# A change to a kernel

A Trainium2 kernel in raw Bass. Each change is traced through the code before it is run; then its result is given, and at the end why.

## The inputs

From the reference program:

~~~python
D_MODEL = 1024
BATCH = 1
SEQ = 2048
DEPTH = 1
N_MIXERS = 2
NORM_EPS = 1e-6
GLA_HEADS = 4
GLA_DK = D_MODEL // 2
GLA_DV = D_MODEL
GLA_DK_HEAD = GLA_DK // GLA_HEADS
GLA_DV_HEAD = GLA_DV // GLA_HEADS
GLA_RANK = 16
GLA_TAU = 16.0
GLA_CHUNK = 64
GLA_IN = 2 * GLA_DK + GLA_DV + GLA_RANK + GLA_DV
DSW_HEADS = 16
DSW_HEAD_DIM = D_MODEL // DSW_HEADS
DSW_WIDTH = DSW_HEADS * DSW_HEAD_DIM
DSW_GROUPS = ((128, 1), (512, 4), (2048, 16))
N_GROUPS = len(DSW_GROUPS)
DSW_IN = N_GROUPS * 3 * DSW_WIDTH + DSW_WIDTH
REL_BUCKETS = 32
REL_MAX_DIST = 2048
D_MIX = D_MODEL
M_HEADS = 4
M_DH = 96
M_W = M_HEADS * M_DH
M_CHUNK = 64
M_CONV = 4
A_HEADS = 6
A_KV = 2
A_DH = 64
A_W = A_HEADS * A_DH
A_KVW = A_KV * A_DH
WINDOW = 128
S_HEADS = 4
S_DH = 64
S_W = S_HEADS * S_DH
S_BLOCK = 128
EPS = 1e-6
SPLITS = (M_W, M_W, M_HEADS, M_HEADS, M_W,
          A_W, A_KVW, A_KVW, A_W,
          S_W, S_W, S_W, S_W)
N_IN = int(sum(SPLITS))
_drawn_inputs = setup_inputs
def setup_inputs(seed=0):
    out = dict(first_inputs(seed))
    for name, value in second_inputs(seed + 1).items():
        if name != "x":
            out[name + "_2"] = value
    return out
def setup_inputs(seed=0):
    import zlib
    import numpy as np
    out = dict(_drawn_inputs(seed))
    spreads = {}
    factors = {'g_post_2': 4.102,
     'm_conv_b_2': 6.072,
     'm_b_i_2': 64.0,
     'm_b_f_2': 24.224,
     'm_norm_g_2': 5.266,
     'm_skip_2': 8.0,
     'a_sinks_2': 25.303}
    for name, (base, spread) in spreads.items():
        noise = np.random.default_rng([zlib.crc32(name.encode()), seed]).standard_normal(out[name].shape)
        drawn = base * np.exp(spread * noise) if base else spread * noise
        out[name] = __import__('jax').numpy.asarray(drawn.astype(out[name].dtype))
    for name, factor in factors.items():
        out[name] = (out[name] * factor).astype(out[name].dtype)
    return out
~~~

## The kernel

This version passes the check below. Parts that the changes do not touch are left out, as marked.

~~~python
from contextlib import ExitStack
import concourse.bass as bass
from concourse import mybir
ALU = mybir.AluOpType
ACT = mybir.ActivationFunctionType
AX = mybir.AxisListType
F32 = mybir.dt.float32
BF16 = mybir.dt.bfloat16
U32 = mybir.dt.uint32
P = 128
S = 2048
D = 1024
T = 128
NT = S // T
KB = D // P
EPS = 1e-6
# ... lines 17 to 20 left out
CH = 64
# ... lines 22 to 24 left out
GA = 32
# ... lines 26 to 28 left out
    def __init__(self, eng, sem, base):
        self.eng, self.sem, self.base, self.n = eng, sem, base, 0
# ... lines 31 to 34 left out
def phase_semaphores(nc, ctx, prefix):
    held = []
    def sem(name):
        held.append(nc.alloc_semaphore(prefix + name))
        return held[-1]
# ... lines 40 to 44 left out
def gla_phase(nc, x, c, ada_w, ada_b, ada_b_cols, norm_g, w_in, w_alpha, b_alpha, norm_h, w_out, final_g, x1,
              w_all, h_hi, h_lo, mod, all_in, w_2, c_2_row, w_mod_t, b_mod_2, g_pre_2, w2_hi, w2_lo):
    with ExitStack() as ctx:
        def sb(name, shape, dt=F32):
            return ctx.enter_context(nc.sbuf_tensor("g_" + name, shape, dt))
        sem = phase_semaphores(nc, ctx, "g_")
# ... lines 51 to 54 left out
        wo_hi, wo_lo = wo_hl[:, 0], wo_hl[:, 1]
# ... lines 56 to 62 left out
        used = [0]
        def carve(n):
            at = used[0]
            used[0] += n
            assert used[0] <= NS * GIN
            return arena[:, at:at + n]
# ... lines 69 to 92 left out
        cols = sb("cols", [P, 200])
# ... lines 94 to 104 left out
        bal_col, eps_col, one_col = cols[:, 64:68], cols[:, 68:69], cols[:, 69:70]
# ... lines 106 to 112 left out
        O, KV = [O0, O1], [KV0, KV1]
# ... lines 114 to 122 left out
        q_in = [sem(f"q_in{n}") for n in range(KB)]
        ring_in = [sem(f"ring_in{n}") for n in range(8)]
        x_in = [sem(f"x_in{n}") for n in range(2)]
# ... lines 126 to 146 left out
        def slot(j):
            return piece[:, j % 2 * W2P:(j % 2 + 1) * W2P]
# ... lines 149 to 160 left out
            def wait(name, v):
                if not (isinstance(v, int) and v <= 0):
                    sp.wait_ge(s[name], v)
# ... lines 164 to 309 left out
            def wait(name, v):
                if not (isinstance(v, int) and v <= 0):
                    act.wait_ge(s[name], v)
# ... lines 313 to 469 left out
        def _(dve):
            def wait(name, v):
                if not (isinstance(v, int) and v <= 0):
                    dve.wait_ge(s[name], v)
# ... lines 474 to 653 left out
            def gate_sums(half):
                for g in range(half * KB, (half + 1) * KB):
                    kb, _, at = gate_item(g)
                    dve.wait_ge(ring_in[at], 16 * gate_turn(g))
# ... lines 658 to 706 left out
        def _(pe):
            def wait(name, v):
                if not (isinstance(v, int) and v <= 0):
                    pe.wait_ge(s[name], v)
# ... lines 711 to 724 left out
            pe.wait_ge(s["consts_ready"], 1)
# ... lines 726 to 730 left out
            def sum_modulation():
                for n in range(16):
                    pe.wait_ge(s["mod_acc"], KB * (n // 8 + 1))
                    ins = pe.matmul(KV0[:, n:n + 1], acc[:, n * P:(n + 1) * P], ones[:, 0:1], start=(n == 0), stop=(n == 15),
                                    skip_group_check=True)
# ... lines 736 to 769 left out
            def low_rank():
                cs = slice(A0, A0 + GA)
                for half in range(2):
                    for l, r in ((wi_hi, h_hi), (wi_hi, h_lo), (wi_lo, h_hi)):
                        for j in range(4):
                            kb = 4 * half + j
                            ins = pe.matmul(A[j * GA:(j + 1) * GA, 0:T], l[:, kb, cs], r[:, kb, :],
                                            start=(half == 0 and l is wi_hi and r is h_hi), stop=(half == 1 and l is wi_lo),
                                            skip_group_check=True, tile_position=(0, j * GA))
                ins.then_inc(s["glr_done"], 1)
            def tile(i, par, first=False, last=False):
# ... lines 781 to 820 left out
                for h in range(GH):
                    keys, queries = slice(h * T, h * T + CH), slice(h * T + CH, (h + 1) * T)
# ... lines 823 to 862 left out
MH, MD = 4, 96
MW = MH * MD
MB = MW // P
PIECES = [(h, b) for h in range(MH) for b in range(h * MD // P, ((h + 1) * MD - 1) // P + 1)]
TAPS = 4
AH, AKV, AD = 6, 2, 64
AG = AH // AKV
AW = AH * AD
WINDOW = 128
SH, SD = 4, 64
SW = SH * SD
FROW = 32
PARTS = [("i", MH), ("pad", FROW - MH), ("f", MH), ("u", MW), ("mz", MW), ("aq", AW), ("ak", AKV * AD), ("mv", MW),
         ("av", AKV * AD), ("az", AW), ("sq", SW), ("sk", SW), ("sz", SW), ("sv", SW)]
C0 = {n: sum(w for _, w in PARTS[:k]) for k, (n, _) in enumerate(PARTS)}
NIN = sum(w for _, w in PARTS)
W2_GROUPS = (C0["mz"], MW, AW + AKV * AD, MW + AKV * AD, AW, 2 * SW, 2 * SW)
assert sum(W2_GROUPS) == NIN
W2 = NIN + D + FROW - MH
# ... lines 882 to 885 left out
N_SIDE = N_W2 + N_MOD
assert N_SIDE == PER_TILE * (NT - 2)
# ... lines 888 to 894 stand in the diff
        w_hi, w_lo = (w_all[:, n * KB * NIN:(n + 1) * KB * NIN].rearrange("p (k n) -> p k n", k=KB) for n in range(2))
        SIZE = 23800
        arena = sb("arena", [P, SIZE])
        used = [0]
        def carve(n, dt=F32):
            at = used[0]
            used[0] += n if dt == F32 else n // 2
            assert used[0] <= SIZE, used[0]
            v = arena[:, at:used[0]]
            return v if dt == F32 else v.bitcast(dt)
# ... lines 905 to 908 left out
        u_sb = carve3(MB, T + TAPS - 1)
        cv, ec, cu, skc = (carve3(MB, T) for _ in range(4))
        ct = ec
        va, vw = carve3(MH, MD + 1), carve3(MH, MD + 1)
        qT, kT, k_tok = carve3(MH, T), carve3(MH, T), carve3(MH, MD)
        dx = carve3(MH, T)
# ... lines 915 to 921 stand in the diff
        av = carve(AKV * AD)
        av_hl = carve(2 * 3 * AKV * AD, BF16).rearrange("p (v s n) -> p v s n", v=2, s=3)
        sc = carve3(AH, 2 * T)
        ya = carve(AG * T)
        ya_hl = carve(2 * AG * T, BF16).rearrange("p (s n) -> p s n", s=2)
        sqk, sv = carve(2 * SW), carve(SW)
        sqk_hl = carve(4 * SW, BF16).rearrange("p (s n) -> p s n", s=2)
        rows = carve(10 * T)[0:MH, :].rearrange("p (n t) -> p n t", n=10)
# ... lines 930 to 943 left out
        cols = sb("cols", [P, 176])
        at = [0]
# ... lines 946 to 950 left out
        eps_col, one_col, floor_col, ssx, lnx, rsx = (col(1) for _ in range(6))
# ... lines 952 to 968 left out
        sem = phase_semaphores(nc, ctx, "m_")
        s = {n: sem(n) for n in names}
        x_in = [sem(f"x_in{n}") for n in range(2)]
# ... lines 972 to 980 left out
            def wait(name, v):
                if not (isinstance(v, int) and v <= 0):
                    eng.wait_ge(s[name], v)
# ... lines 984 to 988 left out
        def _(sp):
# ... lines 990 to 992 left out
            for n, (h, b) in enumerate(PIECES):
                at, end = max(h * MD, b * P), min((h + 1) * MD, (b + 1) * P)
                for dst, src in ((wq_sb, wq), (wk_sb, wk)):
                    small.append((dst[at - b * P:end - b * P, n, :], src[h, at - h * MD:end - h * MD, :]))
            assert len(small) == SMALL
# ... lines 998 to 1007 stand in the diff
            def tile(i, par, half, first, last):
                if not last:
                    wait("xn_done", i)
                    sp.dma_start(xs[:, 1 - par, :], x1[(i + 1) * T:(i + 2) * T, :]).then_inc(x_in[1 - par], 16)
                if first:
                    sp.dma_start(gate_d.rearrange("(b p) -> p b", p=P), mod[:, 16:24], allow_slow_non_contiguous=True)\
# ... lines 1014 to 1017 left out
                for g in range(2):
                    ps = slice(g * SD, (g + 1) * SD)
                    for v in range(2):
                        dst = sq_d[bass.ds(i * SD, SD), :].rearrange("r (v b g t) -> r v b g t", v=2, b=2, g=2)
                        sp.dma_start(dst[:, v, :, g, :], sqk_hl[ps, v, 0:SW].rearrange("p (b t) -> p b t", b=2))\
                          .then_inc(s["sq_out"], 16)
                        dst = sk_d[bass.ds(i * P + v * SD, SD), :].rearrange("r (b g t) -> r b g t", b=2, g=2)
                        sp.dma_start(dst[:, :, g, :], sqk_hl[ps, v, SW:2 * SW].rearrange("p (b t) -> p b t", b=2))\
                          .then_inc(s["sk_out"], 16)
                if not first:
# ... lines 1028 to 1039 stand in the diff
            sp.wait_ge(s["gate_out"], 16)
        @block.gpsimd
        def _(pool):
            wait = waiter(pool)
            n_pre = [0]
            def pre(ins):
                n_pre[0] += 1
                ins.then_inc(s["pool_pre"], 1)
                pool.wait_ge(s["pool_pre"], n_pre[0])
# ... lines 1049 to 1055 left out
            pre(pool.affine_select(out=ident[:], in_=ident[:], compare_op=ALU.not_equal, fill=1.0, base=0,
                                   pattern=[[-1, P]], channel_multiplier=1))
# ... lines 1058 to 1060 left out
            pre(pool.affine_select(out=sel_f[:], in_=sel_f[:], compare_op=ALU.not_equal, fill=1.0, base=0,
                                   pattern=[[-1, MH], [0, P]], channel_multiplier=1))
# ... lines 1063 to 1065 left out
            pre(pool.affine_select(out=maskneg[:], in_=maskneg[:], compare_op=ALU.is_ge, fill=MASKED, base=0,
                                   pattern=[[1, T]], channel_multiplier=-1))
            for v in (u_sb, C_st[0], m_0):
                pool.memset(v, 0.0)
            pool.memset(va[:, :, MD:MD + 1], 1.0).then_inc(s["consts_ready"], 1)
            pool.wait_ge(s["consts_ready"], 1)
# ... lines 1072 to 1075 left out
            pre(pool.affine_select(out=bias, in_=bias, compare_op=ALU.is_ge, fill=MASKED, base=WINDOW,
                                   pattern=[[0, AH], [-1, 2 * T]], channel_multiplier=1))
            pool.affine_select(out=bias, in_=bias, compare_op=ALU.is_ge, fill=MASKED, base=-1,
                               pattern=[[0, AH], [1, 2 * T]], channel_multiplier=-1).then_inc(s["bias_ready"], 1)
            pool.wait_ge(s["consts_in"], 16 * SMALL)
# ... lines 1081 to 1087 left out
            def split_ym(i):
                pool.wait_ge(s["ym_done"], i + 1)
                wait("ym_out", 16 * i)
                pool.tensor_tensor(ym_hl[:, 0], ym, wide1(T), ALU.mult).then_inc(s["ym_split"], 1)
                pool.wait_ge(s["ym_split"], 2 * i + 1)
                pool.tensor_tensor(ym_hl[:, 1], ym, ym_hl[:, 0], ALU.subtract).then_inc(s["ym_split"], 1)
            def split_ya(i):
                pool.wait_ge(s["ya_done"], i + 1)
                wait("ya_out", 16 * i)
                pool.tensor_tensor(ya_hl[:, 0], ya, ones[:].broadcast_to([P, AG * T]), ALU.mult).then_inc(s["ya_split"], 1)
                pool.wait_ge(s["ya_split"], 2 * i + 1)
                pool.tensor_tensor(ya_hl[:, 1], ya, ya_hl[:, 0], ALU.subtract).then_inc(s["ya_split"], 1)
            def tile(i, par, half, first, last):
# ... lines 1101 to 1119 left out
                slot = i % 3
# ... lines 1121 to 1123 left out
                pool.tensor_tensor(av_hl[:, 1, slot, :], av, av_hl[:, 0, slot, :], ALU.subtract).then_inc(s["av_lo"], 1)
# ... lines 1125 to 1129 left out
                pool.tensor_tensor(sqk_hl[:, 0], sqk, ones[:].broadcast_to([P, 2 * SW]), ALU.mult)\
                    .then_inc(s["sqk_split"], 1)
                pool.wait_ge(s["sqk_split"], 2 * i + 1)
# ... lines 1133 to 1138 stand in the diff
        @block.scalar
        def _(act):
            wait = waiter(act)
            act.preload_act_table_set("natural_log_exp_and_others")
            def x_stats(i, par, half, link):
                act.wait_ge(x_in[par], 16 * (half + par))
# ... lines 1145 to 1167 left out
            def weights(i, first):
                act.wait_ge(s["max_done"], i + 1)
                act.activation(es, es, ACT.Exp)
                for n in range(AH):
                    at = sc[:, n, T if first else 0:2 * T]
                    ins = act.activation(at, at, ACT.Exp, bias=ngm[:, n:n + 1], accum_out=sm[:, n:n + 1])
                ins.then_inc(s["p_done"], 1)
            def tile(i, par, half, first, last):
# ... lines 1176 to 1182 left out
                act.activation(ft, ft, ACT.Ln, bias=one_col[0:MH]).then_inc(s["gate_abs"], 1)
                wait("silu_done", i)
                wait("sz_out", 16 * (i - 1) if not first else 0)
# ... lines 1186 to 1223 left out
                act.activation(sqk[:, 0:SW], G1[:, 0:SW], ACT.Copy, scale=SD ** -0.5).then_inc(s["sqk_copied"], 1)
                act.activation(sqk[:, SW:2 * SW], G1[:, SW:2 * SW], ACT.Copy).then_inc(s["sqk_copied"], 1)
# ... lines 1226 to 1235 left out
                wait("sv_out", 16 * i)
                act.activation(sv, G1[:, 0:SW], ACT.Copy).then_inc(s["sv_copied"], 1)
# ... lines 1238 to 1245 left out
            act.wait_ge(s["consts_ready"], 1)
            all_tiles(tile)
        @block.vector
        def _(dve):
# ... lines 1250 to 1290 left out
            def p_low(i):
                for n, bank in enumerate(turned_banks(i)):
                    dve.wait_ge(s["p_hi"], 3 * i + n + 1)
                    k0 = 1 if i == 0 else 0
                    hi, lo = (pT_hl[:, v, 4 * n:4 * n + 4, :].rearrange("p (h k) t -> p h k t", k=2)[:, :, k0:2] for v in range(2))
                    dve.tensor_tensor(lo, bank[:].rearrange("p (h k t) -> p h k t", h=2, k=2)[:, :, k0:2], hi, ALU.subtract)\
                       .then_inc(s["p_lo"], 1)
            def window_out(i, par):
# ... lines 1299 to 1301 left out
                dve.tensor_tensor(ya, B6[:, 0:AG * T], z_sb[par][:, 384:768], ALU.mult).then_inc(s["ya_done"], 1)
# ... lines 1303 to 1414 left out
            dve.wait_ge(s["consts_ready"], 1)
            dve.wait_ge(s["consts_in"], 16 * SMALL)
# ... lines 1417 to 1421 left out
        def _(pe):
# ... lines 1423 to 1443 left out
            pe.wait_ge(s["consts_ready"], 1)
# ... lines 1445 to 1465 left out
            def p_times_v(i, first):
# ... lines 1467 to 1470 left out
                for n, (half, v, p) in enumerate(terms):
                    slot = (i if half else i - 1) % 3
                    for g in range(AKV):
                        gs = slice(g * AD, (g + 1) * AD)
                        ins = pe.matmul(B6[gs, 0:AG * T].rearrange("p (j t) -> p j t", j=AG), av_hl[:, v, slot, gs],
                                        pT[:, p, g, :, half, :], start=(n == 0), stop=(n == len(terms) - 1),
                                        skip_group_check=True)
# ... lines 1478 to 1484 left out
            def window_scores(i, par, first):
                for head in range(AH):
                    g, j = head // AG, head % AG
                    ps, js = slice(g * AD, (g + 1) * AD), slice(j * T, (j + 1) * T)
                    for half in range(1 if first else 0, 2):
                        slot = par if half else 1 - par
                        at = (head % 2) * 2 * T + half * T
# ... lines 1492 to 1495 left out
            def tile(i, par, half, first, last):
# ... lines 1497 to 1542 left out
                if first:
                    pe.wait_ge(s["consts_in"], 16 * SMALL)
# ... lines 1545 to 1602 left out
            turn_h(NT - 1)
NY = (MW + AW + SW) // P
# ... lines 1605 to 1618 stand in the diff
        zs = [sb(f"zs{n}", [P, 512]) for n in range(NH)]
# ... lines 1620 to 1629 stand in the diff
        y_sb = sb("y_sb", [P, UNITS, 512])
# ... lines 1631 to 1653 stand in the diff
                if v > 0:
                    eng.wait_ge(s[name], v)
            return wait
        COUNT = [UNITS * (n + 1) for n in range(NP2)]
        BASE = [sum(COUNT[:n]) for n in range(NP2 + 1)]
        NU = BASE[NP2]
# ... lines 1660 to 1673 left out
        at = 0
        for step in range(START, STEPS):
            room = (len(blocks) * (step + 1 - START)) // (STEPS - START) + 1
            n_here = 0
            while at < len(blocks) and at < room + 8 and n_here < 2:
# ... lines 1679 to 1683 left out
                y_at.setdefault(step, []).append(blocks[at])
                at += 1
                n_here += 1
        tail_blocks = blocks[at:]
        def y_end(step):
            return [(n, k) for n, k, b in y_at.get(step, []) if b == (NY if n < LAST else EARLY) - 1]
# ... lines 1690 to 1722 stand in the diff
                    sp.dma_start(xr[n % 2][:, tt, :], x1[rows, :]).then_inc(s["x_in"], 16)
            def store(n):
                for tt in range(2):
                    rows = slice((2 * n + tt) * T, (2 * n + tt + 1) * T)
                    if n < LAST:
                        sp.wait_ge(s["y_used"], 4 * n + 2 * (tt + 1))
# ... lines 1729 to 1757 stand in the diff
                    sp.wait_ge(s["x_out"], 32 * (n - 2))
                    load_x(n - 1)
            for n in range(NP2 - 3, NP2):
                store(n)
                if n == NP2 - 3:
                    sp.wait_ge(s["x_out"], 32 * (n + 1))
                    load_x(NP2 - 1)
            sp.wait_ge(s["x_out"], 32 * NP2)
# ... lines 1766 to 1788 stand in the diff
                pool.wait_ge(s["y_scaled"], 4 * n + 2 * tt + h + 1)
                pool.tensor_tensor(xr[n % 2][:, tt, half], xr[n % 2][:, tt, half], y_sb[:, 2 * tt + h, :], ALU.add)\
                    .then_inc(s["y_used"], 1)
            for step in range(STEPS + 6):
                g, k = step - SOFT, (step - SOFT) % UNITS
                if 0 <= g < NU:
                    pool.wait_ge(s["sp_done"], g + 1)
                    wait("cs_done", g - NH + 3)
                    pool.tensor_tensor(hi[g % NH][:], sp_[k], one_col.broadcast_to([P, 512]), ALU.mult).then_inc(s["hi_done"], 1)
# ... lines 1798 to 1800 left out
                            y_add(n, k // 2, h)
        @block.scalar
# ... lines 1803 to 1809 stand in the diff
                if unit(g)[3]:
                    act.wait_ge(s["z_read"], g + 1)
                    act.activation(ab[k], zs[g % NH][:], ACT.Abs).then_inc(s["abs_done"], 1)
                else:
                    act.wait_ge(s["z_done"], g + 1)
                    act.activation(ab[k], Z[g % NZ][:], ACT.Abs).then_inc(s["abs_done"], 1)
# ... lines 1816 to 1818 left out
                act.activation(ab[k], ab[k], ACT.Ln, bias=one_col).then_inc(s["ln_done"], 1)
# ... lines 1820 to 1823 left out
            def ys_high(n):
                act.wait_ge(s["ys_done"], n + 1)
                wait("y_done", UNITS * (n - SIDES + 1))
                act.activation(ys_hi[n % SIDES][:].rearrange("p b t -> p (b t)"), ys, ACT.Copy).then_inc(s["ys_hi_done"], 1)
# ... lines 1828 to 1868 left out
            for k in range(UNITS):
                y_square(LAST, k)
# ... lines 1871 to 1877 stand in the diff
            def heads2(v):
                return v.rearrange("p (h t) -> p h t", h=2)
            def z_copy(g):
                n, u, k, diagonal, pair = unit(g)
                wait("arg_done", g - NH + 1)
                dve.wait_ge(s["z_done" if diagonal else "abs_done"], g + 1)
# ... lines 1884 to 1889 left out
            def softplus(g):
# ... lines 1891 to 1894 left out
                dve.scalar_tensor_tensor(sp_[k], zs[g % NH][:], 0.0, ab[k], ALU.max, ALU.add).then_inc(s["sp_done"], 1)
            def low(g):
                dve.wait_ge(s["hi_done"], g + 1)
                dve.tensor_tensor(lo[g % NH][:], sp_[g % UNITS], hi[g % NH][:], ALU.subtract).then_inc(s["lo_done"], 1)
            def exponent(g):
                k = g % UNITS
                dve.wait_ge(s["cs_done"], g + 1)
                wait("av_done", g - 3)
                dve.tensor_tensor(ar[k][:], zs[g % NH][:], C[k % 2][:], ALU.subtract).then_inc(s["arg_done"], 1)
# ... lines 1904 to 1912 stand in the diff
                dve.wait_ge(s["ys_hi_done"], n + 1)
                dve.tensor_tensor(ys_lo[side][:].rearrange("p b t -> p (b t)"), ys,
                                  ys_hi[side][:].rearrange("p b t -> p (b t)"), ALU.subtract).then_inc(s["ys_lo_done"], 1)
# ... lines 1916 to 1920 left out
            def y_scale(n, tt, halves=(0, 1)):
                dve.wait_ge(s["row_done"], 1)
                dve.wait_ge(s["y_stat"], 2 * n + tt + 1)
                for h in halves:
                    half = slice(h * 512, (h + 1) * 512)
                    yt = y_sb[:, 2 * tt + h, :]
                    dve.scalar_tensor_tensor(yt, yt, rsy[:, tt:tt + 1], gp_row[:, half], ALU.mult, ALU.mult)\
                       .then_inc(s["y_scaled"], 1)
                    if n == LAST:
                        dve.wait_ge(s["x_in"], 32 * (n + 1))
                        dve.wait_ge(s["y_scaled"], 4 * n + 2 * tt + h + 1)
                        dve.tensor_tensor(xr[n % 2][:, tt, half], xr[n % 2][:, tt, half], yt, ALU.add).then_inc(s["y_last"], 1)
            for step in range(STEPS):
                if 0 <= step - SUMS < NU:
                    exponent(step - SUMS)
# ... lines 1936 to 1964 left out
            for tt in range(2):
                y_scale(LAST, tt)
# ... lines 1967 to 1977 stand in the diff
                wait("abs_done", g - NZ + 1)
                for j in range(2):
# ... lines 1980 to 1986 stand in the diff
                n, u, k, diagonal, pair = unit(g)
                bank = C[k % 2]
                pe.wait_ge(s["lo_done"], g + 1)
                wait("arg_done", g - 1)
# ... lines 1991 to 2000 stand in the diff
                if u == 0:
                    wait("ys_done", n)
                if u == 0 and n < 5:
                    pe.wait_ge(v_in[n], 16)
# ... lines 2005 to 2011 left out
            def y_product(n, k, b, first, last):
                side, tt, h = n % SIDES, k // 2, k % 2
                ts, cs = slice(tt * T, (tt + 1) * T), slice(h * 512, (h + 1) * 512)
# ... lines 2015 to 2021 left out
                else:
                    y_hi, y_lo = (v[side][:, b - EARLY, ts] for v in (ys_hi, ys_lo))
                pe.matmul(bank[:], y_hi, wo_hi[:, b, cs], start=first, stop=False)
                pe.matmul(bank[:], y_hi, wo_lo[:, b, cs], start=False, stop=False)
                ins = pe.matmul(bank[:], y_lo, wo_hi[:, b, cs], start=False, stop=last)
                if last:
                    ins.then_inc(s["y_done"], 1)
# ... lines 2029 to 2037 stand in the diff
                y_product(n, k, b, b == 0, b == (NY if n < LAST else EARLY) - 1)
            scores(0)
# ... lines 2040 to 2057 left out
def build(nc, a, out):
    def dram(name, shape, dt=F32):
        return nc.dram_tensor(name, shape, dt, kind="Internal").ap()
    x1 = dram("x1", [S, D])
    ym_d, ya_d = dram("ym_d", [NT * P, 2 * MB * T], BF16), dram("ya_d", [NT * P, 2 * AG * T], BF16)
    sq_d, sk_d = dram("sq_d", [NT * SD, 2 * SH * T], BF16), dram("sk_d", [NT * P, SH * T], BF16)
    sv_d, sz_d = dram("sv_d", [S, SW]), dram("sz_d", [S, SW])
    w2_hi, w2_lo, gate_d = dram("w2_hi", [D, W2], BF16), dram("w2_lo", [D, W2], BF16), dram("gate_d", [D])
    with ExitStack() as ctx:
        w_all = ctx.enter_context(nc.sbuf_tensor("w_all", [P, 2 * KB * NIN], BF16))
        h_hi = ctx.enter_context(nc.sbuf_tensor("h_hi", [P, KB, T], BF16))
        h_lo = ctx.enter_context(nc.sbuf_tensor("h_lo", [P, KB, T], BF16))
        mod = ctx.enter_context(nc.sbuf_tensor("mod", [P, 3 * KB], F32))
        sem = phase_semaphores(nc, ctx, "x_")
        all_in = [sem(f"all_in{n}") for n in range(len(W2_GROUPS))]
        gla_phase(nc, a["x"], a["c_cols"], a["ada_w"], a["ada_b"], a["ada_b_cols"], a["norm_g_cols"], a["gla_w_in"],
# ... lines 2074 to 2083 stand in the diff
         ('b_mod_2', 0, 3 * D, P), ('g_pre_2', 0, D, P), ('m_conv_w_2', 0, TAPS * MW, P),
         ('m_conv_b_2', 0, MW, P), ('m_norm_g_2', 0, MW, P), ('m_skip_2', 0, MW, P), ('m_b_i_2', 0, MH, MH),
         ('m_b_f_2', 0, MH, MH)]
_OUTS = [((1, S, D), 'float32')]
def _w_in_2_columns():
# ... lines 2089 to 2091 left out
    at, lies = 0, {}
# ... lines 2093 to 2112 left out
    for name, lo, hi, width in _COLS:
# ... lines 2114 to 2128 left out
~~~

## The check

Each version is built for the chip and then run in the instruction-level simulator with its race detector on. The run must end, and the outputs must be finite and agree with the reference within bounds. A version can fail by a data race, a semaphore race, a deadlock, NaN or inf, wrong values, a read of memory that it has not written, or a refusal by the build. The simulator fills memory that was never written with NaN and refuses most reads of bytes that still belong to an earlier tile. The race detector takes semaphore waits and drains, with what follows from them, as order. Queue order serves between TensorE's matmuls and transposes, except in the row-tile case below; on another engine it does not order a compute instruction's write after an earlier compute instruction's read, whatever the distance. It also counts as data races, when nothing orders them, two engines on one PSUM bank and 32-partition quadrant, reads included; two matmuls from different row tiles of one tiling mode into one bank and quadrant; and two Pool instructions in which different Q7 cores both read or both write the same 16 partitions, the cores being counted from each operand's start partition. A wait on an engine's compute instruction covers its earlier compute instructions. Most reads of SBUF or PSUM bytes last written under another tensor's name are refused, padding included.

## Change 1, to the kernel above

~~~diff
--- before.py
+++ after.py
@@ -888,7 +888,7 @@
 MASKED = -1e30
 SLOPES = [2.0 ** (-8.0 * (h + 1) / AH) for h in range(AH)]
 def mix_phase(nc, x1, w_all, h_hi, h_lo, mod, all_in, g_pre, conv_w, conv_b, wq, wk, b_i, b_f, norm_h, skip, sinks,
-              ym_d, ya_d, sq_d, sk_d, sv_d, sz_d, gate_d):
+              ym_d, ya_d, sq_d, sk_d, sv_d, sz_d, gate_d, stick):
     with ExitStack() as ctx:
         def sb(name, shape, dt=F32):
             return ctx.enter_context(nc.sbuf_tensor("m_" + name, shape, dt))
@@ -915,7 +915,7 @@
         C_st = [carve3(MH, MD + 1) for _ in range(NC)]
         nb, hh = carve3(MH, MD + 1), carve3(MH, MD)
         ym = carve3(MB, T)
-        ym_hl = carve(2 * MB * T, BF16).rearrange("p (s b t) -> p s b t", s=2, b=MB)
+        ym_hl = stick.ym_hl
         q_st = carve(AKV * AG * T, BF16).rearrange("p (g n) -> p g n", g=AKV)
         k_st = carve(2 * AKV * T, BF16).rearrange("p (s g t) -> p s g t", s=2, g=AKV)
         k_lo = carve(2 * AKV * T, BF16).rearrange("p (s g t) -> p s g t", s=2, g=AKV)
@@ -998,10 +998,13 @@
             sp.wait_ge(s["w_zeroed"], 2)
             for dst, src in small:
                 sp.dma_start(dst, src).then_inc(s["consts_in"], 16)
+            def load_front():
+                stick.load_k(sp, 0)
+                stick.load_q(sp, 0)
             def store_ym(i):
                 wait("ym_split", 2 * (i + 1))
                 sp.dma_start(ym_d[bass.ds(i * P, P), :], ym_hl.rearrange("p s h t -> p (s h t)"))\
-                  .then_inc(s["ym_out"], 16)
+                  .then_inc(stick.last_ym_out if i == NT - 1 else s["ym_out"], 16)
             def store_ya(i):
                 wait("ya_split", 2 * (i + 1))
                 sp.dma_start(ya_d[bass.ds(i * P, P), :], ya_hl.rearrange("p s n -> p (s n)")).then_inc(s["ya_out"], 16)
@@ -1028,12 +1031,26 @@
                     store_ya(i - 1)
                 wait("sv_copied", i + 1)
                 sp.dma_start(sv_d[bass.ds(i * P, P), :], sv).then_inc(s["sv_out"], 16)
+                if last:
+                    load_front()
                 wait("silu_done", i + 1)
                 sp.dma_start(sz_d[bass.ds(i * P, P), :], z_sb[par][:, 768:1024]).then_inc(s["sz_out"], 16)
             all_tiles(tile)
+            stick.load_k(sp, 1)
+            stick.load_q(sp, 1)
+            stick.load_v(sp, 0)
+            sp.wait_ge(s["ym_out"], 16 * 2)
+            sp.wait_ge(s["ya_out"], 16 * 2)
+            stick.load_yz(sp, 0)
             store_ya(NT - 1)
+            stick.load_wo(sp)
+            stick.load_v(sp, 1)
+            stick.load_k(sp, 2)
+            stick.load_q(sp, 2)
             store_ym(NT - 1)
-            for n in ("ym_out", "ya_out", "sv_out", "sz_out"):
+            stick.load_v(sp, 2)
+            sp.wait_ge(s["ym_out"], 16 * (NT - 1))
+            for n in ("ya_out", "sv_out", "sz_out"):
                 sp.wait_ge(s[n], 16 * NT)
             for n in ("sq_out", "sk_out"):
                 sp.wait_ge(s[n], 64 * NT)
@@ -1133,6 +1150,19 @@
                 pool.tensor_tensor(sqk_hl[:, 1], sqk, sqk_hl[:, 0], ALU.subtract).then_inc(s["sqk_split"], 1)
                 pool.wait_ge(s["silu_rec"], i + 1)
                 pool.tensor_tensor(z_sb[par], z_sb[par], e_sb, ALU.mult).then_inc(s["silu_done"], 1)
+                if i == 1:
+                    stick_consts()
+            def stick_consts():
+                pre(pool.memset(stick.eps_col, EPS))
+                pre(pool.memset(stick.one_col, 1.0))
+                for m, op, b, sign in ((stick.tri, ALU.is_ge, 0, 1), (stick.unt, ALU.is_gt, 0, -1)):
+                    pre(pool.memset(m, 1.0))
+                    pre(pool.affine_select(out=m, in_=m, compare_op=op, fill=0.0, base=b, pattern=[[-sign, P]],
+                                           channel_multiplier=sign))
+                for n in range(2):
+                    pre(pool.memset(stick.cap[:, n], -MASKED))
+                    pre(pool.affine_select(out=stick.cap[:, n], in_=stick.cap[:, n], compare_op=ALU.is_gt, fill=MASKED,
+                                           base=-T * (1 - n), pattern=[[1, 2 * T]], channel_multiplier=-1))
             all_tiles(tile)
             split_ya(NT - 1)
             split_ym(NT - 1)
@@ -1605,14 +1635,80 @@
 T2 = 2 * T
 NP2 = S // T2
 UNITS = 4
-def stick_phase(nc, x1, g_post, w2_hi, w2_lo, gate_d, ym_d, ya_d, sq_d, sk_d, sv_d, sz_d, out):
+SIDES, Q_SIDES = 4, 3
+class StickInputs:
+    def __init__(self, nc, ctx, sem, w_all, w2_hi, w2_lo, ym_d, ya_d, sq_d, sk_d, sv_d, sz_d):
+        self.w2_hi, self.w2_lo, self.ym_d, self.ya_d, self.sq_d, self.sz_d = w2_hi, w2_lo, ym_d, ya_d, sq_d, sz_d
+        self.k_blocks, self.v_blocks = (d.rearrange("(n p) f -> p n f", p=P) for d in (sk_d, sv_d))
+        used = [0]
+        def carve(n, dt=BF16):
+            at = used[0]
+            used[0] += n if dt == BF16 else 2 * n
+            assert used[0] <= 2 * KB * NIN
+            v = w_all[:, at:used[0]]
+            return v if dt == BF16 else v.bitcast(dt)
+        def slot(at):
+            return (at(2 * T2, F32).rearrange("p (b t) -> p b t", b=2),
+                    at(4 * MB * T).rearrange("p (a v b t) -> p a v b t", a=2, v=2, b=MB),
+                    at(4 * AW).rearrange("p (a v b t) -> p a v b t", a=2, v=2, b=AW // P))
+        self.k_c = carve(NT * SH * T).rearrange("p (n f) -> p n f", n=NT)
+        self.v_c = carve(NT * SW, F32).rearrange("p (n f) -> p n f", n=NT)
+        self.q = [carve(2 * SH * T2).rearrange("p (v h t) -> p v h t", v=2, h=SH) for _ in range(Q_SIDES)]
+        self.wo_hi, self.wo_lo = (carve(NY * D).rearrange("p (k d) -> p k d", k=NY) for _ in range(2))
+        self.yz = [slot(carve) for _ in range(SIDES - 1)]
+        self.new_slot = slot
+        def sb(name, shape, dt=F32):
+            return ctx.enter_context(nc.sbuf_tensor("b_" + name, shape, dt))[:]
+        self.tri, self.unt = sb("tri", [P, P], BF16), sb("unt", [P, P], BF16)
+        self.cap = sb("cap", [P, 2, T2])
+        cols = sb("cols", [P, 2])
+        self.eps_col, self.one_col = cols[:, 0:1], cols[:, 1:2]
+        self.last_ym_out, self.wo_in = sem("last_ym_out"), sem("wo_in")
+        self.ym_hl = sb("ym_hl", [P, 2, MB, T], BF16)
+        self.k_in = [sem(f"k_in{n}") for n in range(5)]
+        self.v_in = [sem(f"v_in{n}") for n in range(5)]
+        self.q_in = [sem(f"q_in{side}") for side in range(Q_SIDES)]
+        self.yz_in = [sem(f"yz_in{side}") for side in range(SIDES)]
+    def load_k(self, sp, n):
+        a, b = 2 * n, 2 * n + 2 if n < 4 else NT
+        sp.dma_start(self.k_c[:, a:b], self.k_blocks[:, a:b]).then_inc(self.k_in[n], 16)
+    def load_v(self, sp, n):
+        a, b = 2 * n, 2 * n + 2 if n < 4 else NT
+        sp.dma_start(self.v_c[:, a:b], self.v_blocks[:, a:b]).then_inc(self.v_in[n], 16)
+    def load_q(self, sp, n):
+        side = n % Q_SIDES
+        src = self.sq_d[2 * n * SD:(2 * n + 2) * SD, :].rearrange("(a r) (c t) -> r c a t", a=2, t=T)
+        for half in range(2):
+            dst = self.q[side][half * SD:(half + 1) * SD].rearrange("p v h (a t) -> p (v h) a t", a=2)
+            for a in range(2):
+                sp.dma_start(dst[:, :, a], src[:, :, a]).then_inc(self.q_in[side], 16)
+    def load_yz(self, sp, n):
+        side = n % SIDES
+        rows = slice(2 * n * P, (2 * n + 2) * P)
+        sz, ym, ya = self.yz[side]
+        for tt in range(2):
+            sp.dma_start(sz[:, :, tt * T:(tt + 1) * T], self.sz_d[(2 * n + tt) * P:(2 * n + tt + 1) * P, :].rearrange("p (b t) -> p b t", b=2))\
+              .then_inc(self.yz_in[side], 16)
+        for dst, src in ((ym, self.ym_d), (ya, self.ya_d)):
+            sp.dma_start(dst.rearrange("p a v b t -> p a (v b t)"), src[rows, :].rearrange("(a p) f -> p a f", a=2))\
+              .then_inc(self.yz_in[side], 16)
+    def load_wo(self, sp):
+        for dst, src in ((self.wo_hi, self.w2_hi), (self.wo_lo, self.w2_lo)):
+            sp.dma_start(dst, src[:, NIN:NIN + D].rearrange("(k p) n -> p k n", p=P)).then_inc(self.wo_in, 16)
+def stick_phase(nc, x1, g_post, gate_d, stick, out):
     with ExitStack() as ctx:
         def sb(name, shape, dt=F32):
             return ctx.enter_context(nc.sbuf_tensor("s_" + name, shape, dt))
-        SIDES = 4
-        wo_hi, wo_lo = sb("wo_hi", [P, NY, D], BF16), sb("wo_lo", [P, NY, D], BF16)
-        k_c = sb("k_c", [P, NT, SH * T], BF16)
-        v_c = sb("v_c", [P, NT, SW])
+        wo_hi, wo_lo, k_c, v_c, q_sb = stick.wo_hi, stick.wo_lo, stick.k_c, stick.v_c, stick.q
+        yz_4 = sb("yz_4", [P, 4 * T2 + 4 * MB * T + 4 * AW], BF16)[:]
+        yz_used = [0]
+        def carve_4(n, dt=BF16):
+            at = yz_used[0]
+            yz_used[0] += n if dt == BF16 else 2 * n
+            v = yz_4[:, at:yz_used[0]]
+            return v if dt == BF16 else v.bitcast(dt)
+        stick.yz.append(stick.new_slot(carve_4))
+        sz_sb, ym_sb, ya_sb = ([slot[n] for slot in stick.yz] for n in range(3))
         ab = [sb(f"ab{n}", [P, 512])[:] for n in range(UNITS)]
         sp_ = [sb(f"sp{n}", [P, 512])[:] for n in range(UNITS)]
         NH = 6
@@ -1620,10 +1716,6 @@
         ar = [sb(f"ar{n}", [P, 512]) for n in range(UNITS)]
         hi = [sb(f"hi{n}", [P, 512], BF16) for n in range(NH)]
         lo = [sb(f"lo{n}", [P, 512], BF16) for n in range(NH)]
-        q_sb = [sb(f"q{n}", [P, 2, SH, T2], BF16) for n in range(2)]
-        sz_sb = [sb(f"sz{n}", [P, 2, T2]) for n in range(SIDES)]
-        ym_sb = [sb(f"ym{n}", [P, 2, 2, MB, T], BF16) for n in range(SIDES)]
-        ya_sb = [sb(f"ya{n}", [P, 2, 2, AW // P, T], BF16) for n in range(SIDES)]
         ys = sb("ys", [P, 512])[:]
         ys_hi, ys_lo = ([sb(f"ys_{v}{n}", [P, 2, T2], BF16) for n in range(SIDES)] for v in ("hi", "lo"))
         xr = [sb(f"xr{n}", [P, 2, D]) for n in range(2)]
@@ -1631,23 +1723,18 @@
         y_part = sb("y_part", [P, UNITS, 512])
         junk = sb("junk", [P, 512], BF16)
         gp_row, g_row = sb("gp_row", [P, D]), sb("g_row", [P, D])
-        tri, unt = sb("tri", [P, P], BF16), sb("unt", [P, P], BF16)
-        cap = sb("cap", [P, 2, T2])
+        tri, unt, cap, eps_col, one_col = stick.tri, stick.unt, stick.cap, stick.eps_col, stick.one_col
         cols = sb("cols", [P, 64])
-        eps_col, one_col = cols[:, 24:25], cols[:, 25:26]
         ssy, sst, lny, rsy = cols[:, 26:30], cols[:, 30:32], cols[:, 32:34], cols[:, 34:36]
         banks = [ctx.enter_context(nc.psum_tensor(f"s_bank{b}", [P, 512], F32)) for b in range(8)]
         NZ = 3
         Z, C, O, M = banks[0:3], banks[3:5], banks[5], banks[6:8]
-        names = ("consts_in pool_pre consts_ready wo_in row_done x_in x_out "
+        names = ("consts_in row_done x_in x_out "
                  "z_done z_read abs_done abs_exp ln_done sp_done hi_done lo_done cs_done arg_done a_done av_done "
                  "ys_done ys_hi_done ys_lo_done y_done y_read part_read y_sq y_stat_mid y_stat y_scaled y_used y_last").split()
         sem = phase_semaphores(nc, ctx, "s_")
         s = {n: sem(n) for n in names}
-        k_in = [sem(f"k_in{n}") for n in range(5)]
-        v_in = [sem(f"v_in{n}") for n in range(5)]
-        q_in = [sem(f"q_in{side}") for side in range(2)]
-        yz_in = [sem(f"yz_in{side}") for side in range(SIDES)]
+        k_in, v_in, q_in, yz_in, wo_in = stick.k_in, stick.v_in, stick.q_in, stick.yz_in, stick.wo_in
         block = ctx.enter_context(nc.Block())
         def waiter(eng):
             def wait(name, v):
@@ -1690,33 +1777,12 @@
         @block.sync
         def _(sp):
             wait = waiter(sp)
-            k_blocks, v_blocks = (d.rearrange("(n p) f -> p n f", p=P) for d in (sk_d, sv_d))
-            def load_k(n):
-                a, b = 2 * n, 2 * n + 2 if n < 4 else NT
-                sp.dma_start(k_c[:, a:b], k_blocks[:, a:b]).then_inc(k_in[n], 16)
-            def load_v(n):
-                a, b = 2 * n, 2 * n + 2 if n < 4 else NT
-                sp.dma_start(v_c[:, a:b], v_blocks[:, a:b]).then_inc(v_in[n], 16)
             def load_q(n):
-                side = n % 2
-                wait("z_done", BASE[n - 1] if n >= 2 else 0)
-                for tt in range(2):
-                    ts = slice(tt * T, (tt + 1) * T)
-                    for half in range(2):
-                        sp.dma_start(q_sb[side][half * SD:(half + 1) * SD, :, :, ts].rearrange("p v h t -> p (v h) t"),
-                                     sq_d[(2 * n + tt) * SD:(2 * n + tt + 1) * SD, :].rearrange("r (n t) -> r n t", t=T))\
-                          .then_inc(q_in[side], 16)
+                wait("z_done", BASE[n - Q_SIDES + 1] if n >= Q_SIDES else 0)
+                stick.load_q(sp, n)
             def load_yz(n):
-                side = n % SIDES
                 wait("y_done", UNITS * (n - SIDES + 1))
-                for tt in range(2):
-                    ts = slice(tt * T, (tt + 1) * T)
-                    rows = slice((2 * n + tt) * P, (2 * n + tt + 1) * P)
-                    sp.dma_start(sz_sb[side][:, :, ts], sz_d[rows, :].rearrange("p (b t) -> p b t", b=2))\
-                      .then_inc(yz_in[side], 16)
-                    sp.dma_start(ym_sb[side][:, tt].rearrange("p s b t -> p (s b t)"), ym_d[rows, :]).then_inc(yz_in[side], 16)
-                    sp.dma_start(ya_sb[side][:, tt].rearrange("p s h t -> p (s h t)"), ya_d[rows, :])\
-                      .then_inc(yz_in[side], 16)
+                stick.load_yz(sp, n)
             def load_x(n):
                 for tt in range(2):
                     rows = slice((2 * n + tt) * T, (2 * n + tt + 1) * T)
@@ -1729,29 +1795,20 @@
                     else:
                         sp.wait_ge(s["y_last"], 2 * (tt + 1))
                     sp.dma_start(out[rows, :], xr[n % 2][:, tt, :]).then_inc(s["x_out"], 16)
-            load_k(0)
-            load_q(0)
-            load_k(1)
-            load_q(1)
-            for n in range(2):
-                load_v(n)
-            load_k(2)
-            load_v(2)
-            load_yz(0)
-            load_k(3)
-            for dst, src in ((wo_hi, w2_hi), (wo_lo, w2_lo)):
-                sp.dma_start(dst[:], src[:, NIN:NIN + D].rearrange("(k p) n -> p k n", p=P)).then_inc(s["wo_in"], 16)
-            load_v(3)
             load_yz(1)
-            load_k(4)
-            load_v(4)
+            stick.load_k(sp, 3)
+            stick.load_v(sp, 3)
+            sp.wait_ge(stick.last_ym_out, 16)
+            stick.load_k(sp, 4)
+            stick.load_v(sp, 4)
             for dst, src in ((g_row[:], gate_d), (gp_row[:], g_post[0])):
                 sp.dma_start(dst, src.partition_broadcast(P)).then_inc(s["consts_in"], 16)
             load_x(0)
             load_x(1)
             for n in range(1, NP2):
+                if n + 2 < NP2:
+                    load_q(n + 2)
                 if n + 1 < NP2:
-                    load_q(n + 1)
                     load_yz(n + 1)
                 if n >= 3:
                     store(n - 3)
@@ -1766,23 +1823,6 @@
         @block.gpsimd
         def _(pool):
             wait = waiter(pool)
-            n_pre = [0]
-            def pre(ins):
-                n_pre[0] += 1
-                ins.then_inc(s["pool_pre"], 1)
-                pool.wait_ge(s["pool_pre"], n_pre[0])
-            pre(pool.memset(eps_col, EPS))
-            pre(pool.memset(one_col, 1.0))
-            for m, op, b in ((tri, ALU.is_ge, 0), (unt, ALU.is_gt, 0)):
-                pre(pool.memset(m[:], 1.0))
-                sign = 1 if m is tri else -1
-                pre(pool.affine_select(out=m[:], in_=m[:], compare_op=op, fill=0.0, base=b, pattern=[[-sign, P]],
-                                       channel_multiplier=sign))
-            for n in range(2):
-                pre(pool.memset(cap[:, n], -MASKED))
-                pre(pool.affine_select(out=cap[:, n], in_=cap[:, n], compare_op=ALU.is_gt, fill=MASKED,
-                                       base=-T * (1 - n), pattern=[[1, T2]], channel_multiplier=-1))
-            pool.memset(cols[:, 42:43], 0.0).then_inc(s["consts_ready"], 1)
             def y_add(n, tt, h):
                 half = slice(h * 512, (h + 1) * 512)
                 pool.wait_ge(s["x_in"], 32 * (n + 1))
@@ -1803,7 +1843,6 @@
         def _(act):
             wait = waiter(act)
             act.preload_act_table_set("natural_log_exp_and_others")
-            act.wait_ge(s["consts_ready"], 1)
             def z_abs_exp_ln(g):
                 k = g % UNITS
                 wait("sp_done", g - 3)
@@ -1871,7 +1910,6 @@
         @block.vector
         def _(dve):
             wait = waiter(dve)
-            dve.wait_ge(s["consts_ready"], 1)
             def rows():
                 dve.wait_ge(s["consts_in"], 32)
                 dve.tensor_tensor(gp_row[:], gp_row[:], g_row[:], ALU.mult).then_inc(s["row_done"], 1)
@@ -1904,9 +1942,9 @@
             def gate(n):
                 side = n % SIDES
                 dve.wait_ge(s["av_done"], BASE[n + 1])
-                dve.wait_ge(yz_in[side], 96 * (n // SIDES + 1))
+                dve.wait_ge(yz_in[side], 64 * (n // SIDES + 1))
                 wait("ys_lo_done", n)
-                dve.tensor_tensor(ys, O[:], sz_sb[side][:].rearrange("p b t -> p (b t)"), ALU.mult)\
+                dve.tensor_tensor(ys, O[:], sz_sb[side].rearrange("p b t -> p (b t)"), ALU.mult)\
                    .then_inc(s["ys_done"], 1)
             def ys_low(n):
                 side = n % SIDES
@@ -1967,11 +2005,10 @@
         @block.tensor
         def _(pe):
             wait = waiter(pe)
-            pe.wait_ge(s["consts_ready"], 1)
             def scores(g):
                 n, u, k, diagonal, pair = unit(g)
                 if u == 0:
-                    pe.wait_ge(q_in[n % 2], 64 * (n // 2 + 1))
+                    pe.wait_ge(q_in[n % Q_SIDES], 64 * (n // Q_SIDES + 1))
                     if n < 5:
                         pe.wait_ge(k_in[n], 16)
                 wait("z_read", g - NZ + 1)
@@ -1980,7 +2017,7 @@
                     h = 2 * (k % 2) + j
                     keys = k_c[:, 2 * pair + (1 - k // 2), h * T:(h + 1) * T]
                     for v in range(2):
-                        ins = pe.matmul(Z[g % NZ][:, j * T2:(j + 1) * T2], keys, q_sb[n % 2][:, v, h, :],
+                        ins = pe.matmul(Z[g % NZ][:, j * T2:(j + 1) * T2], keys, q_sb[n % Q_SIDES][:, v, h, :],
                                         start=(v == 0), stop=(v == 1))
                 ins.then_inc(s["z_done"], 1)
             def sums(g):
@@ -1991,10 +2028,10 @@
                 start = diagonal and k < 2
                 if not start:
                     pk = (g - 2) % NH
-                    pe.matmul(bank[:], unt[:], hi[pk][:], start=False, stop=False, skip_group_check=True)
-                    pe.matmul(bank[:], unt[:], lo[pk][:], start=False, stop=False, skip_group_check=True)
-                pe.matmul(bank[:], tri[:], hi[g % NH][:], start=start, stop=False, skip_group_check=True)
-                pe.matmul(bank[:], tri[:], lo[g % NH][:], start=False, stop=True, skip_group_check=True)\
+                    pe.matmul(bank[:], unt, hi[pk][:], start=False, stop=False, skip_group_check=True)
+                    pe.matmul(bank[:], unt, lo[pk][:], start=False, stop=False, skip_group_check=True)
+                pe.matmul(bank[:], tri, hi[g % NH][:], start=start, stop=False, skip_group_check=True)
+                pe.matmul(bank[:], tri, lo[g % NH][:], start=False, stop=True, skip_group_check=True)\
                   .then_inc(s["cs_done"], 1)
             def values(g):
                 n, u, k, diagonal, pair = unit(g)
@@ -2029,9 +2066,9 @@
             def y_early(n, k, b):
                 if b == 0:
                     if n == 0 and k == 0:
-                        pe.wait_ge(s["wo_in"], 32)
+                        pe.wait_ge(wo_in, 32)
                     if k == 0:
-                        pe.wait_ge(yz_in[n % SIDES], 96 * (n // SIDES + 1))
+                        pe.wait_ge(yz_in[n % SIDES], 64 * (n // SIDES + 1))
                     done = UNITS * n + k - 1
                     wait("y_read", min(done, UNITS * LAST))
                     wait("part_read", done - UNITS * LAST)
@@ -2074,10 +2111,11 @@
                   a["gla_w_alpha"], a["gla_b_alpha_cols"], a["gla_norm_g"], a["gla_w_out"], a["final_g"], x1,
                   w_all, h_hi, h_lo, mod, all_in, a["w_2"], a["c_2"][0], a["w_mod_2_t"], a["b_mod_2_cols"], a["g_pre_2_cols"],
                   w2_hi, w2_lo)
+        stick = StickInputs(nc, ctx, sem, w_all, w2_hi, w2_lo, ym_d, ya_d, sq_d, sk_d, sv_d, sz_d)
         mix_phase(nc, x1, w_all, h_hi, h_lo, mod, all_in, a["g_pre_2_cols"], a["m_conv_w_2_cols"],
                   a["m_conv_b_2_cols"], a["m_wq_2"][0], a["m_wk_2"][0], a["m_b_i_2_cols"], a["m_b_f_2_cols"],
-                  a["m_norm_g_2_cols"], a["m_skip_2_cols"], a["a_sinks_2"][0], ym_d, ya_d, sq_d, sk_d, sv_d, sz_d, gate_d)
-    stick_phase(nc, x1, a["g_post_2"], w2_hi, w2_lo, gate_d, ym_d, ya_d, sq_d, sk_d, sv_d, sz_d, out[0])
+                  a["m_norm_g_2_cols"], a["m_skip_2_cols"], a["a_sinks_2"][0], ym_d, ya_d, sq_d, sk_d, sv_d, sz_d, gate_d, stick)
+        stick_phase(nc, x1, a["g_post_2"], gate_d, stick, out[0])
 _INS = ['x', 'ada_w', 'ada_b', 'gla_norm_g', 'gla_w_out', 'final_g',
         'c_2', 'g_post_2', 'm_wq_2', 'm_wk_2', 'a_sinks_2']
 _COLS = [('c', 0, D, P), ('ada_b', 0, 2 * D, P), ('norm_g', 0, D, P), ('gla_b_alpha', 0, GH * GDK, P),
~~~

### Trace

1. The hunks in order.
- `mix_phase` takes `stick`, and `ym_hl` leaves the arena for `stick.ym_hl`.
- Sync in mix: `load_front` in the last tile, early loads of k, q, v, yz and wo after it, and `last_ym_out` for store 15.
- Pool in mix: `stick_consts` at `i == 1`.
- New `StickInputs`: carvings in `w_all`, tensors `b_tri`, `b_unt`, `b_cap`, `b_cols`, `b_ym_hl`, and 19 semaphores.
- `stick_phase`: inputs come from `stick`, new `yz_4`, q goes from two sides to three, yz counts go from 96 to 64, and `consts_ready` and `pool_pre` are removed.
- `build`: `StickInputs` is made before `mix_phase`, and `stick_phase` moves inside the outer `with`.

2. Does everything carved fit in `w_all`? `NIN` is 36 + 5·384 + 2·128 + 4·256 = 3236, so `w_all` has 2·8·3236 = 51776 BF16 elements, 103552 bytes. The carvings are k_c 8192, v_c 8192, q 3·2048 = 6144, wo 2·8192 = 16384, yz 3·(1024+1536+1536) = 12288. The total is 51200, so `assert used[0] <= 2 * KB * NIN` holds.

3. Do the loads overwrite weights still in use? `load_front` follows `wait("sv_copied", i + 1)` with i = 15. That copy reads G1 after the sv product, and a wait on it covers TensorE's products up to that one. The PE lines that place the sz and sv products are left out, so the order of a later read cannot be read off. The printed lines show no later weight read.

4. Are the DRAM sources ready? `load_k(0)` and `load_q(0)` read tiles 0 and 1 fourteen tiles later. The Pool lines before the `sqk_hl` rewrite, where a wait on `sq_out` and `sk_out` would stand, are left out. For v, ScalarE runs `wait("sv_out", 16 * i)` before copy i. For sz it runs `wait("sz_out", 16 * (i - 1)...)`. For ym and ya the new lines wait for 32 and Pool's splits wait for 16·i, so at most one store is in flight per semaphore. Tiles 0 and 1 are thus ordered.

5. Last ym store. Stores 0 to 14 give `ym_out` 240, matching `sp.wait_ge(s["ym_out"], 16 * (NT - 1))`. Store 15 gives `last_ym_out` 16. `load_yz(1)` reads tiles 2 and 3 only, and the wait on `last_ym_out` precedes every later yz load, n = 7 included. The source `stick.ym_hl` stays allocated meanwhile, so store 15 in flight is safe.

6. DMA counts. `load_q` issues 2 halves × 2 a = 4 DMAs, 64, matching `64 * (n // Q_SIDES + 1)`. `load_yz` issues 2 + 1 + 1 = 4 DMAs, 64, matching both new waits. `wo_in` gets 32. For q, n = 0, 1, 2 are early. The loop at n = 1 loads q3 after `z_done` reaches BASE[1], the last reader of q0; at n = 5 it loads q7 after BASE[5], the last reader of q4. For yz, n = 0 and 1 are early, the loop brings 2 to 7, and n = 4 waits for `y_done` 4, the end of product 0.

7. Shapes. The q source per a is `[64, 8, 128]`, and the destination "p (v h) a t" at a is the same. The ym and ya destination is `[128, 2, 768]` against "(a p) f -> p a f". They agree.

8. Constants. Who writes `tri`, `unt`, `cap`, `eps_col` and `one_col`? `stick_consts` does, with each `pre` waiting on `pool_pre`, under their own names and in the phase before. This needs `i` to be a Python number. `slot = i % 3` indexing `av_hl` points to that, and `all_tiles` is left out. The removed `consts_ready` waits are replaced by the phase boundary, since every `pre` increment is waited on by Pool before its block ends.

9. Space in mix. Known bytes: `w_all` 103552, h_hi and h_lo 4096, mod 96, arena 23800·4 = 95200, cols 704, making 203648. The new outer tensors add tri and unt 512, cap 2048, cols 8, ym_hl 1536, that is 4104, for 207752. The arena keeps its size although `ym_hl` left it. The Trainium skill (SBUF) gives 224 KiB less 16 KiB of descriptor scratch, 208 KiB = 212992 bytes. That leaves 5240 for allocations in left-out lines, so this total stays open.

10. Space in stick, where the allocations are printed. The old phase ran after `w_all` was released. Its own tensors:
- wo 32768, k_c 16384, v_c 16384, q 8192
- sz 8192, ym 12288, ya 12288, tri, unt and cap 2560
- the rest, kept by the change: ab 8192, sp 8192, zs 12288, ar 8192, hi and lo 12288, ys 2048, ys_hi and ys_lo 8192, xr 16384, y_sb 8192, y_part 8192, junk 1024, the two rows 8192, cols 256, together 101632.

The moved part is 109056, so the old total is 210688, 2304 under 212992.

11. The new total. `stick_phase(nc, x1, a["g_post_2"], gate_d, stick, out[0])` stands inside the `with` that holds `w_all`, `h_hi`, `h_lo` and `mod`. Outer: 103552 + 4096 + 96 + 4104 = 111848. Inner: 101632 + `yz_4` (1024 + 1536 + 1536 = 4096 BF16, 8192 bytes) = 109824. The sum is 221672 bytes.

12. Cross-check by growth: third q side 4096, h_hi and h_lo 4096, mod 96, `ym_hl` 1536, cols 8, unused tail of `w_all` 1152. These make 10984, and 210688 + 10984 = 221672. Against 212992 it is 8680 bytes too many. Could anything overlap? `h_hi`, `h_lo` and `mod` stay in the outer stack to its end, and each `sb` in `stick_phase` is entered in the phase's ExitStack with no earlier exit. It would fit only if the 16 KiB scratch were not reserved (229376 bytes), and no printed line gives up that reservation.

13. PSUM and semaphores. The eight banks of stick are unchanged. The 19 outer semaphores join those of mix, whose list is left out; no total can be formed.

14. Weighing. The handshakes, shapes and slot turns that are printed close. The riskiest new access is `load_front` writing over the weights, held by `sv_copied`. Ahead of all of that stands the allocation at build: the stick phase needs 221672 bytes per partition against 212992, on every schedule. The forecast is a refusal for lack of SBUF space, with the doubt resting on whether this build reserves the scratch.

Verdict before the run: the build refuses it (chance of passing: 35 in 100).

### Result

The version failed with a semaphore race.

~~~text
SemaphoreRace: Pool (I-26509) waits for semaphore $128 s_x_in >= 32, which can be met by SP (I-26339) (incremented it to 16), SP (I-26340) (incremented it to 32) and also by SP (I-26341) (incremented it to 48), SP (I-26342) (incremented it to 64): on hardware the wait may pass after either.
~~~

## Trying a fix

Pool's first `y_add`, n = 0, waits for `s["x_in"]` at 32 * (0 + 1) = 32. SP's `load_x(0)` issues I-26339 and I-26340, which bring 16 and 32; `load_x(1)` issues I-26341 and I-26342, 48 and 64, with no wait between. The later pair is ordered neither after Pool's wait nor after the counted increments, and DMA engines finish independently, so its increments can fill the 32. The shared count is old. Likely the old q2 load, issued behind both x loads and awaited by TensorE, settled them before Pool's wait; the change moved `load_q(2)` into the mix phase and took that cover away. A repair can give each x load in flight its own count. One semaphore per `xr` side keeps both loads early. The DVE wait in `y_scale` shares the slip and moves too.

~~~diff
--- before.py
+++ after.py
@@ -1730,9 +1730,10 @@
         NZ = 3
         Z, C, O, M = banks[0:3], banks[3:5], banks[5], banks[6:8]
-        names = ("consts_in row_done x_in x_out "
+        names = ("consts_in row_done x_out "
                  "z_done z_read abs_done abs_exp ln_done sp_done hi_done lo_done cs_done arg_done a_done av_done "
                  "ys_done ys_hi_done ys_lo_done y_done y_read part_read y_sq y_stat_mid y_stat y_scaled y_used y_last").split()
         sem = phase_semaphores(nc, ctx, "s_")
         s = {n: sem(n) for n in names}
+        x_in = [sem(f"x_in{n}") for n in range(2)]
         k_in, v_in, q_in, yz_in, wo_in = stick.k_in, stick.v_in, stick.q_in, stick.yz_in, stick.wo_in
         block = ctx.enter_context(nc.Block())
@@ -1787,5 +1788,5 @@
                 for tt in range(2):
                     rows = slice((2 * n + tt) * T, (2 * n + tt + 1) * T)
-                    sp.dma_start(xr[n % 2][:, tt, :], x1[rows, :]).then_inc(s["x_in"], 16)
+                    sp.dma_start(xr[n % 2][:, tt, :], x1[rows, :]).then_inc(x_in[n % 2], 16)
             def store(n):
                 for tt in range(2):
@@ -1826,5 +1827,5 @@
             def y_add(n, tt, h):
                 half = slice(h * 512, (h + 1) * 512)
-                pool.wait_ge(s["x_in"], 32 * (n + 1))
+                pool.wait_ge(x_in[n % 2], 32 * (n // 2 + 1))
                 pool.wait_ge(s["y_scaled"], 4 * n + 2 * tt + h + 1)
                 pool.tensor_tensor(xr[n % 2][:, tt, half], xr[n % 2][:, tt, half], y_sb[:, 2 * tt + h, :], ALU.add)\
@@ -1966,5 +1967,5 @@
                        .then_inc(s["y_scaled"], 1)
                     if n == LAST:
-                        dve.wait_ge(s["x_in"], 32 * (n + 1))
+                        dve.wait_ge(x_in[n % 2], 32 * (n // 2 + 1))
                         dve.wait_ge(s["y_scaled"], 4 * n + 2 * tt + h + 1)
                         dve.tensor_tensor(xr[n % 2][:, tt, half], xr[n % 2][:, tt, half], yt, ALU.add).then_inc(s["y_last"], 1)
~~~

On each side the next load comes two groups later, after `x_out` for the group before it on that side, hence after `y_used` and Pool's wait. Counts run 32, 64, 96, 128; the DVE wait for n = 7 asks side 1 for 128. One more semaphore is used in stick. The remaining doubt is a left-out use of `s["x_in"]`, or a later race or handshake that this early stop hid. Chance of passing: 80 in 100.

The patched version passed the check.

The run confirms that one count per `xr` side closes the race and that no further fault stops the simulated run; the patched version was not run on a chip. The patch cures the fault: both early x loads, and the moved input loads, stay as they were, at the price of one more semaphore. The role given to the old q2 load is a guess that rests partly on left-out lines, and no run tests it. The DVE wait in `y_scale` did not share the slip: it runs only for the last group and asked 256, the sum of all sixteen x loads, so no increment was left uncounted. It had to move only because the patch removes `s["x_in"]`.

## Why change 1 failed

The deciding rule is in the Trainium skill (DMA): two DMAs in flight on one semaphore can let a wait pass before the first has landed, because a DMA's engines finish independently. A chip could therefore add `y_sb` to stale `xr[0]`; not run there.

No printed wait separated the two loads before the change. Why the old wait was not reported is not shown; waits on loads issued later likely covered it.

The trace in hindsight. No step visited `s["x_in"]`. Step 6 counted the DMAs for q, yz and wo only, and step 14 still says "The handshakes, shapes and slot turns that are printed close". Multiplying out `32 * (n + 1)` at n = 0 against the four increments of two unseparated `load_x` calls would have singled out this wait, with no printed order to clear it. That the lines were unchanged did not make them safe once the loads around them had moved.

The forecast rested on steps 11 and 12. Their 221672 bytes recount correctly from the printed shapes, but the limit of 212992 did not bind: this version was built and simulated, and the patched version keeps the same allocations. The total lies under the 229376 bytes that step 12 itself mentions. The reserved 16 KiB was taken as enforced by this build, and the result contradicts that, and with it the refusal that step 14 forecasts "on every schedule".

To carry over. When a change moves or retimes DMA loads, recount every semaphore that two unseparated loads share, unchanged ones included. Unless other waits have already settled the first load's increments before it, a wait for the first load's total is sound only if the second load's increments are ordered after that wait or after the increments that it counts.
